# A change to a kernel

A Trainium2 kernel in Tile. Each change is traced through the code before it is run; then its result is given, and at the end why.

## The inputs

From the reference program:

~~~python
D_MODEL = 2048
BATCH = 1
SEQ = 128
DEPTH = 1
DEC_BATCH = 1
DEC_SEQ = 128
PAST_LEN = 128
GRID_W = 64
HEAD_DIM = 128
A_HEADS = 8
A_KV_HEADS = 2
A_GROUP = A_HEADS // A_KV_HEADS
A_WINDOW = 128
BLOCK = 128
B_HEADS = 8
NA_ROWS_MAX = 8
NA_COLS = 16
D_FF = 4 * D_MODEL
ROPE_THETA = 10000.0
EPS = 1e-6
NEG = -1e30
Q_BLOCK = 128
A_Q = A_HEADS * HEAD_DIM
A_KV = A_KV_HEADS * HEAD_DIM
B_QKV = B_HEADS * HEAD_DIM
SPLIT_POINTS = (A_Q, A_Q + A_KV, A_Q + 2 * A_KV, A_Q + 2 * A_KV + B_QKV,
                A_Q + 2 * A_KV + 2 * B_QKV, A_Q + 2 * A_KV + 3 * B_QKV,
                A_Q + 2 * A_KV + 3 * B_QKV + D_MODEL)
IN_WIDTH = A_Q + 2 * A_KV + 3 * B_QKV + 2 * D_MODEL
SCALE = HEAD_DIM ** -0.5
kernel_name = "hybrid_dit_window_gqa_natten_prefix_step"
_drawn_inputs = setup_inputs
def setup_inputs(seed: int = 0) -> dict:
    key = jax.random.key(seed)
    ks = jax.random.split(key, 24)
    f32 = jnp.float32
    def nrm(k, shape, scale):
        return jax.random.normal(k, shape, f32) * scale
    return {
        "x_prompt": nrm(ks[0], (BATCH, SEQ, D_MODEL), 1.0),
        "x_sample": nrm(ks[1], (DEC_BATCH, DEC_SEQ, D_MODEL), 1.0),
        "cache_a_k": nrm(ks[2], (DEC_BATCH, DEPTH, PAST_LEN, A_KV_HEADS, HEAD_DIM), 1.0),
        "cache_a_v": nrm(ks[3], (DEC_BATCH, DEPTH, PAST_LEN, A_KV_HEADS, HEAD_DIM), 1.0),
        "cache_b_k": nrm(ks[4], (DEC_BATCH, DEPTH, PAST_LEN, B_HEADS, HEAD_DIM), 1.0),
        "cache_b_v": nrm(ks[5], (DEC_BATCH, DEPTH, PAST_LEN, B_HEADS, HEAD_DIM), 1.0),
        "c": nrm(ks[6], (DEC_BATCH, D_MODEL), 1.0),
        "c_ctx": nrm(ks[7], (D_MODEL,), 1.0),
        "norm1_w": 1.0 + nrm(ks[8], (DEPTH, D_MODEL), 0.01),
        "norm2_w": 1.0 + nrm(ks[9], (DEPTH, D_MODEL), 0.01),
        "w_ada": nrm(ks[10], (DEPTH, D_MODEL, 6 * D_MODEL), D_MODEL ** -0.5),
        "b_ada": nrm(ks[11], (DEPTH, 6 * D_MODEL), 0.01),
        "w_in": nrm(ks[12], (DEPTH, D_MODEL, IN_WIDTH), D_MODEL ** -0.5),
        "q_norm_a": 1.0 + nrm(ks[13], (DEPTH, HEAD_DIM), 0.01),
        "k_norm_a": 1.0 + nrm(ks[14], (DEPTH, HEAD_DIM), 0.01),
        "q_norm_b": 1.0 + nrm(ks[15], (DEPTH, HEAD_DIM), 0.01),
        "k_norm_b": 1.0 + nrm(ks[16], (DEPTH, HEAD_DIM), 0.01),
        "sink_a": nrm(ks[17], (DEPTH, A_HEADS), 0.5),
        "rpb_b": nrm(ks[18], (DEPTH, B_HEADS, 2 * NA_ROWS_MAX - 1, 2 * NA_COLS - 1), 0.1),
        "w_br_a": nrm(ks[19], (DEPTH, A_Q, D_MODEL), A_Q ** -0.5),
        "w_br_b": nrm(ks[20], (DEPTH, B_QKV, D_MODEL), B_QKV ** -0.5),
        "w_out": nrm(ks[21], (DEPTH, D_MODEL, D_MODEL), D_MODEL ** -0.5),
        "w_up": nrm(ks[22], (DEPTH, D_MODEL, D_FF), D_MODEL ** -0.5),
        "w_down": nrm(ks[23], (DEPTH, D_FF, D_MODEL), D_FF ** -0.5),
    }
def setup_inputs(seed=0):
    import zlib
    import numpy as np
    out = dict(_drawn_inputs(seed))
    spreads = {}
    factors = {'cache_a_k': 2.736,
     'norm1_w': 6.395,
     'norm2_w': 32.191,
     'b_ada': 3.235,
     'q_norm_a': 8.0,
     'k_norm_a': 5.731,
     'q_norm_b': 8.0,
     'k_norm_b': 5.521,
     'sink_a': 8.0,
     'rpb_b': 8.0,
     'cache_a_v': 8.0,
     'cache_b_k': 8.0,
     'cache_b_v': 8.0}
    for name, (base, spread) in spreads.items():
        noise = np.random.default_rng([zlib.crc32(name.encode()), seed]).standard_normal(out[name].shape)
        drawn = base * np.exp(spread * noise) if base else spread * noise
        out[name] = __import__('jax').numpy.asarray(drawn.astype(out[name].dtype))
    for name, factor in factors.items():
        out[name] = (out[name] * factor).astype(out[name].dtype)
    return out
~~~

## The kernel

This version passes the check below. Parts that the changes do not touch are left out, as marked.

~~~python
from contextlib import ExitStack
import numpy as np
import concourse.bass as bass
import concourse.tile as tile
from concourse import mybir
from concourse._compat import with_exitstack
from concourse.masks import make_identity
F32 = mybir.dt.float32
F32R = mybir.dt.float32r
BF16 = mybir.dt.bfloat16
AF = mybir.ActivationFunctionType
OP = mybir.AluOpType
AX = mybir.AxisListType
P = 128
D = 2048
KC = D // P
HD = 128
NH = 8
GRID_W = 64
NA_COLS = 16
DFF = 8192
EPS = 1e-6
NEG = -1e30
SCALE = HD ** -0.5
GEN = 48
JOB_GAP = 5
JOB_AT = (0, 1, 3, 6, 8)
POST_AT = {("kvA", 0): -3, ("qA", 0): 0, ("qA", 1): 3, ("kB", 0): 6, ("qB", 0): 9, ("kB", 1): 13, ("qB", 1): 17}
LA = 4
T_AT = (4, 4)
PREP_IN = (4, 6)
LA_OUT = {3: 3, 4: 2, 5: 2, 6: 2, 7: 2, 8: 2}
RL = 4
SS_AT = (56,60,64,68,136,140,146,150)
FB_DVE = 8
DOT_RATE = ((44, 0.5), (52, 1.15), (72, 0.6), (88, 1.4), (112, 1.0), (120, 1.45), (152, 0.95), (168, 1.1))
DOT_G2 = 8, 3.2
PIECES = [[2 * i, 2 * i + 1] for i in range(8)]
CHUNKS = [2, 2, 2, 4, 6]
ADA_AT = [None, 3, 11, 18, 23, 29, 34, 39]
XS_AT = {1: 6, 2: 15, 3: 26}
COL = {"qA": 0, "kvA": 1024, "qB": 1536, "kB": 2560, "vB": 3584, "gA": 4608, "gB": 6656}
@with_exitstack
def tile_hybrid_step(ctx: ExitStack, tc: tile.TileContext, a):
    nc = tc.nc
    ctx.enter_context(tc.manual_schedule())
    cp = ctx.enter_context(tc.tile_pool(name="consts", bufs=1))
    gp = ctx.enter_context(tc.tile_pool(name="gen", bufs=GEN))
    sp = ctx.enter_context(tc.tile_pool(name="small", bufs=6))
    pacc = ctx.enter_context(tc.tile_pool(name="pacc", bufs=4, space=bass.MemoryType.PSUM))
    paux = ctx.enter_context(tc.tile_pool(name="paux", bufs=4, space=bass.MemoryType.PSUM))
    act, dve, pe, pool, sync = nc.scalar, nc.vector, nc.tensor, nc.gpsimd, nc.sync
    def G(name, dt=F32):
        return gp.tile([P, 1024], dt, name=name, tag="g")
    def SM(n, name):
        return sp.tile([P, 32], F32, name=name, tag="s", bufs=14)[:, :n]
    def bank(name, pool_=None):
        return (pool_ or paux).tile([P, 512], F32, name=name, tag="b")
    def copy(out, in_):
        act.activation(out, in_, AF.Copy)
    def split(hi, lo, full):
        copy(hi, full)
        dve.tensor_tensor(lo, full, hi.bitcast(F32), op=OP.subtract)
    cols = cp.tile([P, 164], F32, name="cols")
    act.dma_start(cols, a["cols"])
    xnT = [G(f"xnT{g}").rearrange("p (k s t) -> p k s t", k=4, s=2) for g in range(4)]
    for g in range(4):
# ... lines 68 to 72 left out
    dve.memset(wm, 0.0)
    ps_warm = bank("ps_warm", pacc)
    def warm(n):
        for _ in range(n):
            pe.matmul(ps_warm, wm[:, 0:P], wm, start=True, stop=True)
    onef = cp.tile([P, P], F32, name="onef")
    dve.memset(onef, 1.0)
    pw = cp.tile([P, 64], F32, name="pw")
    pool.memset(pw, -0.5)
    cpad = cp.tile([P, KC, 32], F32, name="cpad")
    pool.memset(cpad, 0.0)
    ident = cp.tile([P, P], F32, name="ident")
    make_identity(nc, ident)
    inv = cp.tile([P, 1], F32, name="inv")
    pool.memset(inv, 1.0 / (32 * D))
    first = SM(1, "first")
    act.activation(first, pw[:, 0:1], AF.Sigmoid)
    def rsqrt(out, in_, add):
        n = in_.shape[-1]
        t = SM(n, "rs")
        pool.tensor_scalar(t, in_, add, None, op0=OP.add)
        pool.tensor_tensor(out, t, pw[:, :n], op=OP.pow)
    warm(9)
    ps_ss = bank("ps_ss")
    def square_x(g):
        sq = G("sq")
        full = xnT[g].rearrange("p k s t -> p (k s t)")
        act.activation(sq[:, 0:512], full[:, 0:512], AF.Square)
        dve.tensor_tensor(sq[:, 512:1024], full[:, 512:1024], full[:, 512:1024], op=OP.mult)
        for k in range(4):
            pe.matmul(ps_ss[32 * k:32 * k + 32, 0:256], onef[:, 0:32], sq[:, 256 * k:256 * k + 256],
                      start=g == 0, stop=g == 3, tile_position=(0, 32 * k))
    square_x(0)
    sg = SM(32, "sg")
    act.activation(sg, cols[:, 0:32], AF.Sigmoid)
    dve.tensor_tensor(cpad[:, :, 0:2].rearrange("p k s -> p s k"),
                      cols[:, 0:32].rearrange("p (s k) -> p s k", s=2),
# ... lines 110 to 114 left out
    rt = cp.tile([P, 512], F32, name="rt")
    rD, rB = rt[:, 0:256].rearrange("p (s t) -> p s t", s=2), rt[:, 256:512]
    def stat_tok():
        ss = sp.tile([P, 512], F32, name="ss", tag="S", bufs=2)[:, 0:256]
        copy(ss, ps_ss[:, 0:256])
        for s in range(2):
            pe.matmul(ps_ss[:, 256 + s:257 + s], ss[:, s * P:s * P + P], inv, start=True, stop=True)
        dve.tensor_scalar(r, ps_ss[:, 256:258], EPS, None, op0=OP.add)
        pool.tensor_tensor(r, r, pw[:, 0:2], op=OP.pow)
        for s in range(2):
            dve.tensor_scalar(rD[:, s, :], ident, r[:, s:s + 1], None, op0=OP.mult)
    def stat_all():
        ps_r = bank("ps_r")[:, 0:256]
        pe.matmul(ps_r, onef, rD.rearrange("p s t -> p (s t)"), start=True, stop=True)
        copy(rB, ps_r)
    def x_scale(g, k0=0, k1=4):
        v = xnT[g][:, k0:k1].rearrange("p k s t -> p k (s t)")
        dve.tensor_tensor(v, v, rB.unsqueeze(1).to_broadcast([P, k1 - k0, 256]), op=OP.mult)
    def wsrc(w, k0, c0):
        return w[k0 // 2, c0 // 512]
    wsteps = []
    cal = {}
    def at(i, fn):
        cal.setdefault(i, []).append(fn)
    pre = {}
    loads = []
    def load_at(i, fn):
        loads.append((i, len(loads), fn))
    def add_step(src, mm, key, half=0):
        st = {"half": half, "mm": mm, "key": key, "i": len(wsteps)}
        wsteps.append(st)
        def load():
            st["raw"] = G("raw")
            sync.dma_start(st["raw"], src)
        load_at(st["i"] - LA, load)
    def add_w(w, k0, c0, mm, key):
        for half in range(2):
            add_step(wsrc(w, k0 + 2 * half, c0), mm, key, half)
    def prep_hi(st):
        st["hi"] = G("wH", F32R)
        copy(st["hi"], st["raw"])
    def prep_lo(st, k):
        if k == 0:
            st["lo"] = G("wL", F32R)
        c = slice(512 * k, 512 * k + 512)
        dve.tensor_tensor(st["lo"][:, c], st["raw"][:, c], st["hi"].bitcast(F32)[:, c], op=OP.subtract)
    def prep(st):
        if "hi" not in st:
            prep_hi(st)
        if "lo" not in st:
            st["lo"] = G("wL", F32R)
            dve.tensor_tensor(st["lo"], st["raw"], st["hi"].bitcast(F32), op=OP.subtract)
        st.pop("raw")
        st["hl"] = tuple(st.pop(n).rearrange("p (k n) -> p k n", k=2) for n in ("hi", "lo"))
    prep_next = [0]
    def prep_to(end):
        while prep_next[0] < min(len(wsteps), end):
            prep(wsteps[prep_next[0]])
            prep_next[0] += 1
    la_at = {}
    def run():
        loads.sort(key=lambda x: x[:2])
        for st in wsteps:
            while loads and loads[0][0] <= st["i"] + RL:
                loads.pop(0)[2]()
            for j in sorted(j for j in pre if j <= st["i"]):
                for fn in pre.pop(j):
                    fn()
            prep_to(st["i"] + la_at.get(st["i"], LA) + 1)
            st["mm"](st)
            st["hl"] = None
            for fn in cal.pop(st["i"], []):
                fn()
    def mm3(acc, stat, st, first, last, order=(0, 1)):
        wh, wl = st["hl"]
        for k in range(2):
            kk = 2 * st["half"] + k
            for tb in order:
                sh, sl = stat(kk, tb)
                f, l = first and k == 0, last and k == 1
                pe.matmul(acc[tb], sh, wh[:, k, :], start=f, stop=False)
                pe.matmul(acc[tb], sh, wl[:, k, :], start=False, stop=False)
                pe.matmul(acc[tb], sl, wh[:, k, :], start=False, stop=l)
    def pair_load(box, nsub, fb):
        for q in range(4):
            box[fb, q] = G("araw")
            sync.dma_start(box[fb, q], a["w_pair"][nsub, fb][:, 1024 * q:1024 * q + 1024])
    def pair_mm_q(box, j, fb, q):
        if j == 0 and q == 0:
            box["ps"] = bank("ps_ada")
        raw = box.pop((fb, q)).rearrange("p (k n) -> p k n", k=4)
        for k in range(4):
            pe.matmul(box["ps"][32 * k:32 * k + 32, 256 * j:256 * j + 256], cpad[:, 4 * q + k, :], raw[:, k, :],
                      start=j == 0 and q == 0, stop=j == 1 and q == 3, tile_position=(0, 32 * k))
    def pair_mm(box, j, fb):
        for q in range(4):
            pair_mm_q(box, j, fb, q)
    def ada_evac(box, n=512):
        box["S"] = sp.tile([P, 512], F32, name="S", tag="S", bufs=2)
        copy(box["S"][:, 0:n], box.pop("ps")[:, 0:n])
    mod = {}
    def ada_cols(box, nsub, k0, nk):
        shT, scT = mod[nsub]
        ps = bank("ps_sel")
        for i in range(2 * nk):
            pe.transpose(ps[:, i * P:(i + 1) * P], box["S"][:, i * P:(i + 1) * P], ident)
        ks = slice(k0, k0 + nk)
        t = SM(4 * nk, "t")
        dve.tensor_reduce(t.rearrange("p (i m) -> p i m", m=2),
                          ps[:, 0:2 * nk * P].rearrange("p (i j m) -> p i m j", j=4, m=32)[:, :, 0:2, :],
                          axis=AX.X, op=OP.add)
        tv = t.rearrange("p (k w s) -> p w k s", w=2, s=2)
        for w, dst in ((1, scT), (0, shT)):
            b = baT[:, 3 * nsub + w, ks].unsqueeze(2).to_broadcast([P, nk, 2])
            dve.tensor_tensor(dst[:, ks, :], tv[:, w], b, op=OP.add)
        dve.scalar_tensor_tensor(scT[:, ks, :], scT[:, ks, :], 1.0,
                                 nwT[:, nsub, ks].unsqueeze(2).to_broadcast([P, nk, 2]), op0=OP.add, op1=OP.mult)
    for n in range(2):
        mod[n] = (cp.tile([P, KC, 2], F32, name=f"shT{n}"), cp.tile([P, KC, 2], F32, name=f"scT{n}"))
    hH, hL = [None] * 4, [None] * 4
    def make_h(k0, nk):
        shT, scT = mod[0]
        g = k0 // 4
        if k0 % 4 == 0:
            hH[g], hL[g] = (G(f"h{x}{g}", F32R).rearrange("p (k s t) -> p k s t", k=4, s=2) for x in "HL")
        for kk in range(k0, k0 + nk):
            for s in range(2):
                v = xnT[g][:, kk % 4, s, :]
                if s:
                    dve.tensor_scalar(v, v, scT[:, kk, s:s + 1], shT[:, kk, s:s + 1], op0=OP.mult, op1=OP.add)
                else:
                    act.activation(v, v, AF.Identity, scale=scT[:, kk, s:s + 1], bias=shT[:, kk, s:s + 1])
    def split_h(k0, nk):
        g, ks = k0 // 4, slice(k0 % 4, k0 % 4 + nk)
        split(hH[g][:, ks], hL[g][:, ks], xnT[g][:, ks])
    def h_stat(g):
        return lambda kk, tb: (hH[g][:, kk, tb, :], hL[g][:, kk, tb, :])
    w_in = a["w_in"]
    first_units = [("qA", 0), ("qA", 1), ("kvA", 0), ("qB", 0), ("qB", 1), ("kB", 0), ("kB", 1), ("vB", 0), ("vB", 1)]
    late_units = []
    nf = len(first_units)
    units = {}
    def start_steps(u, k0, nk):
        box = {}
        def mm(st, kt):
            if kt == 0:
                box["acc"] = [bank("acc", pacc) for _ in range(2)]
            acc = box["acc"]
            wh, wl = st["hl"]
            last = kt + 2 == nk
            for k in range(2):
                g, kg = divmod(k0 + kt + k, 4)
                for tb in range(2):
                    sh, sl = hH[g][:, kg, tb, :], hL[g][:, kg, tb, :]
                    pe.matmul(acc[tb], sh, wh[:, k, :], start=kt == 0 and k == 0, stop=False)
                    pe.matmul(acc[tb], sh, wl[:, k, :], start=False, stop=False)
                    pe.matmul(acc[tb], sl, wh[:, k, :], start=False, stop=last and k == 1)
            if not last:
                return
            if k0 == 0:
                units[u] = G(f"u_{u[0]}{u[1]}").rearrange("p (s n) -> p s n", s=2)
            for tb in range(2):
                if k0 == 0:
                    copy(units[u][:, tb, :], acc[tb])
                else:
                    dve.tensor_tensor(units[u][:, tb, :], units[u][:, tb, :], acc[tb], op=OP.add)
            box.clear()
        for kt in range(0, nk, 2):
            add_step(wsrc(w_in, k0 + kt, COL[u[0]] + 512 * u[1]), lambda st, kt=kt: mm(st, kt), u)
    def pre_at(i, fn):
        pre.setdefault(i, []).append(fn)
    def mod_pair(f):
        box, k0 = {}, 2 * f
# ... lines 288 to 310 left out
        at(i, lambda g=g: x_scale(g))
    k0 = 0
    for nk in CHUNKS:
        for u in first_units:
            start_steps(u, k0, nk)
        k0 += nk
    def unit(w, c0, ktiles, stat, evac, key, order="both"):
        box = {}
        n = len(ktiles)
        for j, k0 in enumerate(ktiles):
            def mm(st, j=j):
                if j == 0 and st["half"] == 0:
                    box["acc"] = [bank("acc", pacc) for _ in range(2)]
                mm3(box["acc"], stat(j), st, j == 0 and st["half"] == 0, j == n - 1 and st["half"] == 1)
                if j == n - 1 and st["half"] == 1:
                    evac(box["acc"])
            add_w(w, k0, c0, mm, key)
    def unit_raw(u):
        def evac(acc):
            units[u] = G(f"u_{u[0]}{u[1]}").rearrange("p (s n) -> p s n", s=2)
            for tb in range(2):
                copy(units[u][:, tb, :], acc[tb])
        return evac
# ... lines 334 to 337 left out
    def unit_gate(u):
        def evac(acc):
            gates[u] = G(f"g_{u[0]}{u[1]}").rearrange("p (s n) -> p s n", s=2)
            for tb in range(2):
                act.activation(gates[u][:, tb, :], acc[tb], AF.Sigmoid if u in direct else AF.Copy)
        return evac
    direct = {("gA", 2), ("gA", 3)}
    for u in [("gB", n) for n in range(4)] + [("gA", n) for n in range(4)]:
        unit(w_in, COL[u[0]] + 512 * u[1], [0, 4, 8, 12], h_stat, unit_gate(u), u)
    def end_of(key):
        return max(st["i"] for st in wsteps if st["key"] == key)
    K2 = {}
    def load_consts():
        rc = G("rope")[:, 0:256].rearrange("p (a b c) -> p a b c", a=2, b=4)
        sync.dma_start(rc.rearrange("p a b c -> p (a b c)"), a["rope"])
        wb = cp.tile([P, 3, HD], F32, name="wb")
# ... lines 354 to 365 left out
        sk = cp.tile([P, 2, NH], F32, name="sink")
# ... lines 367 to 392 left out
    T = {}
    qk = {}
    def qk_stat(u, nh):
        raw = units[u]
        sq = G("sq").rearrange("p (s h d) -> p s h d", s=2, d=HD)[:, :, 0:nh, :]
        for s in range(2):
            act.activation(sq[:, s].rearrange("p h d -> p (h d)"), raw[:, s, 0:nh * HD], AF.Square)
        ssq, r = SM(2 * nh, "ssq"), SM(2 * nh, "rq")
        dve.tensor_reduce(ssq.rearrange("p (s h) -> p s h", s=2), sq, axis=AX.X, op=OP.add)
        rsqrt(r, ssq, HD * EPS)
        qk[u] = sq, r
    def qk_apply(u, nh):
        name, raw = u[0], units[u]
# ... lines 406 to 441 left out
    def v_out(u):
        pool.dma_start(a["new_b_v"][0, 0, :, 4 * u[1]:4 * u[1] + 4, :].rearrange("t h d -> t (h d)"), units[u][:, 0, :])
# ... lines 444 to 448 left out
        at(i, lambda u=u, nh=nh: qk_stat(u, nh))
# ... lines 450 to 455 left out
        st = {}
        nb = 1 + s
        nk = P * nb
        def kT(h, b):
            if mix == "A":
                return T["kvA", 0][:, s, g, :] if b == 0 else K2["kTcA"][:, g, :]
            return T["kB", g][:, s, h, :] if b == 0 else K2["kTcB"][:, 4 * g + h, :]
        def v(h, b):
            if mix == "A":
                return units["kvA", 0][:, s, 256 + g * P:256 + (g + 1) * P] if b == 0 else K2["ca"][:, 1, g, :]
            return units["vB", g][:, s, h * P:(h + 1) * P] if b == 0 else K2["cbv"][:, 4 * g + h, :]
        def scores():
            q = T["q" + mix, g]
            st["S"] = []
            for i in range(nb):
                st["S"].append(bank("ps_S"))
            hb = 4 // nb
            for h in range(4):
                for b in range(nb):
                    o = ((h % hb) * nb + b) * P
                    pe.matmul(st["S"][h // hb][:, o:o + P], q[:, s, h, :], kT(h, b), start=True, stop=True)
# ... lines 477 to 506 left out
        def normalise():
            den, prob = st["den"], st["P"]
            if mix == "A":
                dve.tensor_tensor(den, den, st["es"], op=OP.add)
            rd = SM(4, "rd")
            dve.reciprocal(rd, den)
            dve.tensor_tensor(prob[:, :, 0:nk], prob[:, :, 0:nk], rd.unsqueeze(2).to_broadcast([P, 4, nk]), op=OP.mult)
        def probs_T():
            st["PT"] = G("probT").rearrange("p (b h q) -> p b h q", b=2, h=4)
            for b in range(nb):
                ps = bank("ps_PT")
                for h in range(4):
                    pe.transpose(ps[:, h * P:(h + 1) * P], st["P"][:, h, b * P:(b + 1) * P], ident)
                copy(st["PT"][:, b].rearrange("p h q -> p (h q)"), ps)
# ... lines 521 to 543 left out
    def sigmoids():
        for u in gates:
            if u not in direct:
                t = gates[u].rearrange("p s n -> p (s n)")
                act.activation(t, t, AF.Sigmoid)
# ... lines 549 to 552 left out
    mt = {}
    def tT(src, hi, lo):
        for s in range(2):
            ps = bank("ps_T")
            for k in range(4):
                pe.transpose(ps[:, k * P:(k + 1) * P], src[:, s, k * P:(k + 1) * P], ident)
            psv = ps.rearrange("p (k t) -> p k t", k=4)
            copy(hi[:, :, s, :], psv)
            dve.tensor_tensor(lo[:, :, s, :], psv, hi[:, :, s, :].bitcast(F32), op=OP.subtract)
    def HL(name):
        return [G(name + x, F32R).rearrange("p (k s t) -> p k s t", k=4, s=2) for x in "HL"]
    def br_unit(n):
        def evac_a(acc):
            for s in range(2):
                dve.tensor_tensor(gates["gA", n][:, s, :], gates["gA", n][:, s, :], acc[s], op=OP.mult)
        def evac_b(acc):
            gb = gates.pop(("gB", n))
            ga = gates.pop(("gA", n))
            for s in range(2):
                dve.tensor_tensor(gb[:, s, :], gb[:, s, :], acc[s], op=OP.mult)
                dve.tensor_tensor(ga[:, s, :], ga[:, s, :], gb[:, s, :], op=OP.add)
            mt[n] = ga
        def stat(mix):
            return lambda j: (lambda kk, tb: (oH[mix, j][:, kk, tb, :], oL[mix, j][:, kk, tb, :]))
        unit(a["w_br_a"], 512 * n, [0, 4], stat("A"), evac_a, ("ya", n))
        unit(a["w_br_b"], 512 * n, [0, 4], stat("B"), evac_b, ("yb", n))
        def trans():
            mH[n], mL[n] = HL(f"m{n}")
            tT(mt.pop(n), mH[n], mL[n])
# ... lines 582 to 588 left out
    def load_x(n):
        x1[n] = G(f"x1_{n}").rearrange("p (s n) -> p s n", s=2)
        for s in range(2):
            sync.dma_start(x1[n][:, s, :], xin[s][:, n * 512:(n + 1) * 512])
    ssq2 = cp.tile([P, 2, 4], F32, name="ssq2")
    def resid(which, acc, n, s):
        t = sp.tile([P, 512], F32, name="t", tag="S", bufs=2)
        dve.tensor_tensor(t, gbc[which, n][:, s, :], acc, op=OP.mult)
        dve.tensor_tensor(x1[n][:, s, :], x1[n][:, s, :], t, op=OP.add)
    def square_sum(n, s):
        t = sp.tile([P, 512], F32, name="t", tag="S", bufs=2)
        act.activation(t, x1[n][:, s, :], AF.Square, accum_out=ssq2[:, s, n:n + 1])
    def m_stat(j):
        return lambda kk, tb: (mH[j][:, kk, tb, :], mL[j][:, kk, tb, :])
# ... lines 603 to 605 left out
    def out_unit(n):
        def evac(acc):
            for s in range(2):
                resid("g1", acc[s], n, s)
                square_sum(n, s)
        unit(a["w_out"], 512 * n, [0, 4, 8, 12], m_stat, evac, ("out", n))
    def split_unit(w, c0, stat, evac_s, key, mid):
        box = {"hl": []}
        tiles = [{} for _ in range(4)]
        def pass_s(s, at_k):
            for j in range(8):
                st = box["hl"][j]
                for k in range(2):
                    kk = 2 * (j % 2) + k
                    sh, sl = stat(j // 2)(kk, s)
                    pe.matmul(box["acc"][s], sh, st[0][:, k, :], start=j == 0 and k == 0, stop=False)
                    pe.matmul(box["acc"][s], sh, st[1][:, k, :], start=False, stop=False)
                    pe.matmul(box["acc"][s], sl, st[0][:, k, :], start=False, stop=j == 7 and k == 1)
                for fn in at_k.get(j, []):
                    fn()
            evac_s(box["acc"][s], s)
        for j in range(4):
            def mm(st, j=j):
                jj = 2 * j + st["half"]
                if jj == 0:
                    box["acc"] = [bank("acc", pacc) for _ in range(2)]
                box["hl"].append(st["hl"])
                stt = st["hl"]
                for k in range(2):
                    kk = 2 * st["half"] + k
                    sh, sl = stat(j)(kk, 0)
                    pe.matmul(box["acc"][0], sh, stt[0][:, k, :], start=jj == 0 and k == 0, stop=False)
                    pe.matmul(box["acc"][0], sh, stt[1][:, k, :], start=False, stop=False)
                    pe.matmul(box["acc"][0], sl, stt[0][:, k, :], start=False, stop=jj == 7 and k == 1)
                for fn in mid.get((0, jj), []):
                    fn()
                if jj == 7:
                    evac_s(box["acc"][0], 0)
                    pass_s(1, {i: mid.get((1, i), []) for i in range(8)})
                    box.clear()
            add_w(w, 4 * j, c0, mm, key)
    for n in range(3):
        out_unit(n)
    h2f, h2H, h2L = {}, {}, {}
    def norm2(s):
        sst, ms, r = SM(1, "ss"), SM(1, "ms"), SM(1, "r")
        dve.tensor_reduce(sst, ssq2[:, s, :], axis=AX.X, op=OP.add)
        dve.tensor_scalar(ms, sst, 1.0 / D, None, op0=OP.mult)
        rsqrt(r, ms, EPS)
        prep_to(end_of(("out", 3)) + 1 + PREP_IN[s])
        for n in range(4):
            if n not in h2f:
                h2f[n] = G(f"h2f{n}").rearrange("p (s n) -> p s n", s=2)
            if n % 2:
                act.activation(h2f[n][:, s, :], x1[n][:, s, :], AF.Copy, scale=r)
            else:
                dve.tensor_scalar(h2f[n][:, s, :], x1[n][:, s, :], r, None, op0=OP.mult)
    def norm2_T(s, g):
        shT, scT = mod[1]
        if g not in h2H:
            h2H[g], h2L[g] = HL(f"h2{g}")
        ps = bank("ps_h2")
        for k in range(4):
            pe.transpose(ps[:, k * P:(k + 1) * P], h2f[g][:, s, k * P:(k + 1) * P], ident)
        full = h2f[g][:, s, :].rearrange("p (k t) -> p k t", k=4)
        for k in range(4):
            kk = 4 * g + k
            if g % 2:
                dve.tensor_scalar(full[:, k, :], ps[:, k * P:(k + 1) * P], scT[:, kk, s:s + 1], shT[:, kk, s:s + 1],
                                  op0=OP.mult, op1=OP.add)
            else:
                act.activation(full[:, k, :], ps[:, k * P:(k + 1) * P], AF.Identity,
                               scale=scT[:, kk, s:s + 1], bias=shT[:, kk, s:s + 1])
    def norm2_split(s, g):
        split(h2H[g][:, :, s, :], h2L[g][:, :, s, :], h2f[g][:, s, :].rearrange("p (k t) -> p k t", k=4))
    def norm2_at(p, s):
        T, S = (lambda g: lambda: norm2_T(s, g)), (lambda g: lambda: norm2_split(s, g))
        j = T_AT[s]
        return {(p, j): [T(0), T(1), S(0)], (p, j + 1): [T(2), T(3), S(1)], (p, j + 2): [S(2), S(3)]}
    def evac_out3(acc, s):
        resid("g1", acc, 3, s)
        square_sum(3, s)
        norm2(s)
    split_unit(a["w_out"], 512 * 3, m_stat, evac_out3, ("out", 3), norm2_at(1, 0))
    aH, aL = {}, {}
    up_r = {}
    def h2_stat(j):
        return lambda kk, tb: (h2H[j][:, kk, tb, :], h2L[j][:, kk, tb, :])
    def up_evac(n, acc, s):
        if n not in up_r:
            up_r[n] = G(f"up{n}").rearrange("p (s n) -> p s n", s=2)
        act.activation(up_r[n][:, s, :], acc, AF.Relu)
        act.activation(up_r[n][:, s, :], up_r[n][:, s, :], AF.Square)
    def up_T(n):
        aH[n], aL[n] = HL(f"a{n}")
        tT(up_r.pop(n), aH[n], aL[n])
    def up_unit(n):
        w, c0 = a["w_up"], 512 * n
        if n == 0:
            split_unit(w, c0, h2_stat, lambda acc, s: up_evac(0, acc, s), ("up", 0), norm2_at(0, 1))
        else:
            unit(w, c0, [0, 4, 8, 12], h2_stat,
                 lambda acc: [up_evac(n, acc[s], s) for s in range(2)], ("up", n))
        at(end_of(("up", n)) + 2, lambda: up_T(n))
    def last_unit(w, c0, ktiles, stat, evac_s, key):
        box = {"hl": {}}
        n = 2 * len(ktiles)
        def mms(q, tb):
            wh, wl = box["hl"][q]
            for k in range(2):
                sh, sl = stat(q // 2)(2 * (q % 2) + k, tb)
                pe.matmul(box["acc"][tb], sh, wh[:, k, :], start=q == 0 and k == 0, stop=False)
                pe.matmul(box["acc"][tb], sh, wl[:, k, :], start=False, stop=False)
                pe.matmul(box["acc"][tb], sl, wh[:, k, :], start=False, stop=q == n - 1 and k == 1)
        for j, k0 in enumerate(ktiles):
            def mm(st, j=j):
                q = 2 * j + st["half"]
                if q == 0:
                    box["acc"] = [bank("acc", pacc) for _ in range(2)]
                box["hl"][q] = st["hl"]
                mms(q, 0)
                if q < n - 2:
                    mms(q, 1)
                if q == n - 1:
                    evac_s(box["acc"], 0)
                    mms(q - 1, 1)
                    mms(q, 1)
                    evac_s(box["acc"], 1)
                    box.clear()
            add_w(w, k0, c0, mm, key)
    dsum = {}
    last = len(PIECES) - 1
    def gate_sum(n):
        d = dsum.pop(n)
        for s in range(2):
            dve.tensor_tensor(d[:, s, :], d[:, s, :], gbc["g2", n][:, s, :], op=OP.mult)
            dve.tensor_tensor(x1[n][:, s, :], x1[n][:, s, :], d[:, s, :], op=OP.add)
    def out_s(acc, n, s):
        resid("g2", acc[s], n, s)
        out = a["y_prompt"] if s == 0 else a["y_sample"]
        sync.dma_start(out[0][:, n * 512:(n + 1) * 512], x1[n][:, s, :])
    def down_unit(p, n):
        def evac(acc):
            if p == 0:
                dsum[n] = G(f"dsum{n}").rearrange("p (s n) -> p s n", s=2)
            for s in range(2):
                if p == last:
                    out_s(acc, n, s)
                elif p == 0:
                    copy(dsum[n][:, s, :], acc[s])
                else:
                    dve.tensor_tensor(dsum[n][:, s, :], dsum[n][:, s, :], acc[s], op=OP.add)
        def stat(j):
            return lambda kk, tb: (aH[PIECES[p][j]][:, kk, tb, :], aL[PIECES[p][j]][:, kk, tb, :])
        if p == last and n == 3:
            last_unit(a["w_down"], 512 * n, [4 * j for j in PIECES[p]], stat, lambda acc, s: out_s(acc, n, s), ("down", p, n))
            return
        unit(a["w_down"], 512 * n, [4 * j for j in PIECES[p]], stat, evac, ("down", p, n))
        if p == last - 1:
            at(end_of(("down", p, n)) + 3, lambda: gate_sum(n))
    for n in PIECES[0]:
        up_unit(n)
    for p in range(len(PIECES)):
        nxt = PIECES[p + 1] if p + 1 < len(PIECES) else []
        for n in nxt[:1]:
            up_unit(n)
        for n in range(4):
            down_unit(p, n)
        for n in nxt[1:]:
            up_unit(n)
    def ex(i, fn):
        extra.setdefault(i, []).append(fn)
    extra = {}
    dp = ctx.enter_context(tc.tile_pool(name="dram", bufs=1, space=bass.MemoryType.DRAM))
    gcol = {n: cp.tile([P, 2, KC], F32, name=f"gc_{n}") for n in ("g1", "g2")}
    cB = {}
    def load_cond(h, tag):
        for s in range(2):
            cB[s, h, tag] = G(f"cB{s}")
            sync.dma_start(cB[s, h, tag], a["crow"][s:s + 1, 1024 * h:1024 * h + 1024].partition_broadcast(P))
    def silu_cond(s, h, tag):
        t, c = G("sgB"), cB[s, h, tag]
        act.activation(t, c, AF.Sigmoid)
        dve.tensor_tensor(c, c, t, op=OP.mult)
    def dot_load(box, job, h):
        which, fb = job
        box["raw"] = G("aT")
        src = a["w_gT"][which == "g2", fb, h] if which in gcol else a["w_adaT"][which, fb - FB_DVE, h]
        sync.dma_start(box["raw"], src)
    def dot(box, job, h, s, tag):
        which, fb = job
        if which in gcol:
            dst, part = gcol[which][:, s, fb:fb + 1], 2 + 3 * (which == "g2")
        else:
            dst, part = mod[1][which][:, fb, s:s + 1], 3 + which
        out = box["raw"] if s else sp.tile([P, 1024], BF16, name="junk", tag="S", bufs=2)
        dve.tensor_tensor_reduce(out, box["raw"], cB[s, h, tag], 1.0, dst if h else baT[:, part, fb:fb + 1],
                                 OP.mult, OP.add, dst)
    def dot_end():
        scT = mod[1][1][:, FB_DVE:KC, :]
        nw = nwT[:, 1, FB_DVE:KC].unsqueeze(2).to_broadcast([P, KC - FB_DVE, 2])
        dve.scalar_tensor_tensor(scT, scT, 1.0, nw, op0=OP.add, op1=OP.mult)
    grow = {}
    def gate_rows(which):
        ps = bank("ps_gr")
        pe.transpose(ps[0:2 * KC, 0:P], gcol[which].rearrange("p s k -> p (s k)"), ident)
        row = sp.tile([P, 512], F32, name="grow", tag="S", bufs=2)[0:2 * KC, 0:P]
        copy(row, ps[0:2 * KC, 0:P])
        grow[which] = dp.tile([2 * KC, P], F32, name=f"gr_{which}")
        sync.dma_start(grow[which], row)
    def gate_bc(which, n):
        gbc[which, n] = G(f"{which}_{n}").rearrange("p (s n) -> p s n", s=2)
        rows = grow[which].rearrange("(s k) f -> s (k f)", s=2)
        for s in range(2):
            sync.dma_start(gbc[which, n][:, s, :], rows[s:s + 1, 512 * n:512 * n + 512].partition_broadcast(P))
    def place(jobs, i0, rate, end):
        out, credit, i = [], 0.0, i0
        for job in jobs:
            while credit < 2.45:
                credit += [r for j, r in rate if j <= i][-1]
                i += 1
            credit -= 2.45
            out.append((i, job))
        assert i < end, (i, end)
        return out
    def dots(jobs, tag):
        for h in range(2):
            i0 = min(i for i, (job, hh) in jobs if hh == h)
            load_at(i0 - 5, lambda h=h: load_cond(h, tag))
            for s in range(2):
                ex(i0 - 3 + s, lambda s=s, h=h: silu_cond(s, h, tag))
        for i, (job, h) in jobs:
            box = {}
            load_at(i - 2, lambda box=box, job=job, h=h: dot_load(box, job, h))
            for s in range(2):
                ex(i + s, lambda box=box, job=job, h=h, s=s: dot(box, job, h, s, tag))
    g1 = [("g1", fb) for fb in range(KC)]
    ss = [(w, fb) for fb in range(FB_DVE, KC) for w in range(2)]
    placed = place([(j, 0) for j in g1 + ss] + [(j, 1) for j in g1 + ss], DOT_RATE[0][0], DOT_RATE, end_of(("out", 2)))
    dots(placed, "a")
    ex(placed[-1][0] + 2, dot_end)
    i = 2 + max(i for i, (job, h) in placed if job[0] == "g1")
    assert i + 6 < end_of(("out", 0)), i
    ex(i, lambda: gate_rows("g1"))
    for n in range(4):
        load_at(max(i + 6, end_of(("out", n)) - 6), lambda n=n: gate_bc("g1", n))
    for c in range(FB_DVE // 2):
        box = {}
        for j in range(2):
            i = SS_AT[2 * c + j]
            load_at(i, lambda box=box, c=c, j=j: pair_load(box, 1, 2 * c + j))
            ex(i, lambda box=box, c=c, j=j: pair_mm(box, j, 2 * c + j))
        ex(i, lambda box=box: ada_evac(box))
        ex(i + 1, lambda box=box, c=c: ada_cols(box, 1, 2 * c, 2))
    assert i + 1 <= end_of(("out", 2)), (i, end_of(("out", 2)))
    i0 = end_of(("up", 2)) + DOT_G2[0]
    g2 = [(i0 + int(DOT_G2[1] * n), (("g2", n % KC), n // KC)) for n in range(2 * KC)]
    dots(g2, "b")
    i = g2[-1][0] + 2
    ex(i, lambda: gate_rows("g2"))
    for n in range(4):
        e = end_of(("down", last - 1, n))
        assert i + 6 < e
        load_at(e - 6, lambda n=n: gate_bc("g2", n))
    e = end_of(("out", 3))
    for i in range(88, 120):
        la_at[i] = 3
    for i, v in LA_OUT.items():
        la_at[e + i] = v
    for i, fns in extra.items():
        cal[i] = fns + cal.get(i, [])
    run()
    assert not cal and not pre, (sorted(cal), sorted(pre))
_INS = ["x_prompt", "x_sample", "cache_a_k", "cache_a_v", "cache_b_k", "cache_b_v", "c", "c_ctx", "norm1_w", "norm2_w",
        "w_ada", "b_ada", "w_in", "q_norm_a", "k_norm_a", "q_norm_b", "k_norm_b", "sink_a", "rpb_b", "w_br_a", "w_br_b",
        "w_out", "w_up", "w_down"]
_OUTS = [("y_prompt", (1, 128, 2048)), ("y_sample", (1, 128, 2048)), ("new_a_k", (1, 1, 128, 2, 128)),
         ("new_a_v", (1, 1, 128, 2, 128)), ("new_b_k", (1, 1, 128, 8, 128)), ("new_b_v", (1, 1, 128, 8, 128))]
def _rope_table():
    n = HD // 4
    pos = np.arange(128)
    inv = np.float32(10000.0) ** (-np.arange(n, dtype=np.float32) / np.float32(n))
    out = np.zeros((128, 2, 4, n), np.float32)
    for i, p in enumerate((pos // GRID_W, pos % GRID_W)):
        ang = p.astype(np.float32)[:, None] * inv
        out[:, 0, 2 * i] = out[:, 0, 2 * i + 1] = np.cos(ang)
        out[:, 1, 2 * i], out[:, 1, 2 * i + 1] = -np.sin(ang), np.sin(ang)
    return out.reshape(128, 2 * HD)
def _layout(x):
    def tiles(w, n=512):
        k, m = w.shape
        return w.reshape(k // 256, 2, P, m // n, n).transpose(0, 3, 2, 1, 4).reshape(k // 256, m // n, P, 2 * n)
    out = {n: x[n] for n in ("x_prompt", "x_sample", "b_ada", "q_norm_a", "k_norm_a", "q_norm_b", "k_norm_b", "sink_a",
                             "cache_a_v", "cache_b_v")}
    for n in ("w_in", "w_br_a", "w_br_b", "w_out", "w_up", "w_down"):
        out[n] = tiles(x[n][0])
    out["xT"] = np.stack([x["x_prompt"][0], x["x_sample"][0]]).reshape(2, P, 4, 4, P).transpose(2, 4, 3, 0, 1).reshape(4, P, 1024)
    rows = np.concatenate([x["c_ctx"], x["c"][0], x["b_ada"][0], x["norm1_w"][0], x["norm2_w"][0]]
                          + [x[n][0] for n in ("q_norm_a", "k_norm_a", "q_norm_b", "k_norm_b")])
    out["cols"] = rows.reshape(164, P).T
    ada = x["w_ada"][0]
    pairs = []
    for p in (0, 3):
        w = ada[:, p * D:(p + 2) * D].reshape(KC, P, 2, KC, P)
        pairs.append(w.transpose(3, 1, 0, 2, 4).reshape(KC, P, KC * 2 * P))
    out["w_pair"] = np.stack(pairs)
    def rows_of(part, f0):
        w = ada[:, part * D + f0 * P:(part + 1) * D]
        return w.reshape(2, 1024, KC - f0, P).transpose(2, 0, 3, 1)
    out["w_adaT"] = np.stack([rows_of(p, FB_DVE) for p in (3, 4)])
    out["w_gT"] = np.stack([rows_of(p, 0) for p in (2, 5)])
    out["crow"] = np.stack([x["c_ctx"], x["c"][0]])
    out["cache_a_kT"] = x["cache_a_k"][0, 0].transpose(2, 1, 0)
    out["cache_b_kT"] = x["cache_b_k"][0, 0].transpose(2, 1, 0)
    q, k = np.arange(P)[:, None], np.arange(P)[None, :]
    rpb = x["rpb_b"][0]
    dr = k // GRID_W - q // GRID_W + rpb.shape[1] // 2
    dc = np.clip(k % GRID_W - q % GRID_W + rpb.shape[2] // 2, 0, rpb.shape[2] - 1)
    out["rpb_qk"] = rpb[:, dr, dc].transpose(1, 0, 2).reshape(P, NH * P)
    return {n: np.ascontiguousarray(v) for n, v in out.items()}
def kernel(**inputs):
    import concourse.bacc as bacc
    from concourse.bass_utils import run_bass_kernel_spmd
    nc = bacc.Bacc("TRN2", target_bir_lowering=False, num_devices=1)
    arrays, aps = {}, {}
    given = _layout({n: np.asarray(inputs[n]) for n in _INS})
    given["rope"] = _rope_table()
    for n, v in given.items():
        arrays[f"in_{n}"] = v
        aps[n] = nc.dram_tensor(f"in_{n}", v.shape, mybir.dt.from_np(v.dtype), kind="ExternalInput").ap()
    for n, shape in _OUTS:
        aps[n] = nc.dram_tensor(f"out_{n}", shape, F32, kind="ExternalOutput").ap()
    with tile.TileContext(nc) as tc:
        tile_hybrid_step(tc, aps)
    r = run_bass_kernel_spmd(nc, [arrays], core_ids=[0])
    return tuple(r.results[0][f"out_{n}"] for n, _ in _OUTS)
~~~

## The check

Each version is built for the chip and then run in the instruction-level simulator with its race detector on. The run must end, and the outputs must be finite and agree with the reference within bounds. A version can fail by a data race, a semaphore race, a deadlock, NaN or inf, wrong values, a read of memory that it has not written, or a refusal by the build. The simulator fills memory that was never written with NaN and refuses most reads of bytes that still belong to an earlier tile. Tile gives a tile its slot at its first write; tiles of one tag take their slots in the order in which the code first writes them, while other ready work may be reordered; a deadlock over slots is found when the kernel is built.

## Change 1, to the kernel above

~~~diff
--- before.py
+++ after.py
@@ -36,6 +36,9 @@
 DOT_RATE = ((44, 0.5), (52, 1.15), (72, 0.6), (88, 1.4), (112, 1.0), (120, 1.45), (152, 0.95), (168, 1.1))
 DOT_G2 = 8, 3.2
 PIECES = [[2 * i, 2 * i + 1] for i in range(8)]
+FAST = {}
+NFAST, T_PAIR = 5, (10, 12)
+LA_MLP = 2
 CHUNKS = [2, 2, 2, 4, 6]
 ADA_AT = [None, 3, 11, 18, 23, 29, 34, 39]
 XS_AT = {1: 6, 2: 15, 3: 26}
@@ -159,6 +162,9 @@
         c = slice(512 * k, 512 * k + 512)
         dve.tensor_tensor(st["lo"][:, c], st["raw"][:, c], st["hi"].bitcast(F32)[:, c], op=OP.subtract)
     def prep(st):
+        if "prep" in st:
+            st.pop("prep")()
+            return
         if "hi" not in st:
             prep_hi(st)
         if "lo" not in st:
@@ -183,6 +189,7 @@
             prep_to(st["i"] + la_at.get(st["i"], LA) + 1)
             st["mm"](st)
             st["hl"] = None
+            st["mm"] = None
             for fn in cal.pop(st["i"], []):
                 fn()
     def mm3(acc, stat, st, first, last, order=(0, 1)):
@@ -733,6 +740,117 @@
                     evac_s(box["acc"], 1)
                     box.clear()
             add_w(w, k0, c0, mm, key)
+    sH, sL = {}, {}
+    def fast_stat(g):
+        h = h2f[g].rearrange("p s (q k t) -> p s q k t", q=2, k=2)
+        a11, a12, a21, a22 = (h[:, s, :, k, :] for s in range(2) for k in range(2))
+        full = G("sfull")
+        t = full.rearrange("p (c q t) -> p c q t", c=4, q=2)
+        sH[g], sL[g] = (G(f"s{x}{g}", F32R) for x in "HL")
+        dve.tensor_tensor(t[:, 0], a21, a22, op=OP.subtract)
+        dve.tensor_tensor(t[:, 1], t[:, 0], a11, op=OP.subtract)
+        dve.tensor_tensor(t[:, 2], a11, a21, op=OP.subtract)
+        dve.tensor_tensor(t[:, 3], a12, t[:, 1], op=OP.add)
+        split(sH[g], sL[g], full)
+        sH[g], sL[g] = (x.rearrange("p (c q t) -> p c q t", c=4, q=2) for x in (sH[g], sL[g]))
+    def up_pair(p):
+        n0, n1 = PIECES[p]
+        w, box, key = a["w_up"], {}, ("up", n0)
+        fast = FAST[p]
+        def mm(name, stat, hi, lo, l, finish=()):
+            acc, f = box[name], name not in box["begun"]
+            box["begun"].add(name)
+            pe.matmul(acc, stat[0], hi, start=f, stop=False)
+            pe.matmul(acc, stat[0], lo, start=False, stop=False)
+            pe.matmul(acc, stat[1], hi, start=False, stop=l)
+        def x(j, k, s):
+            g, kk = j // 2, 2 * (j % 2) + k
+            return h2H[g][:, kk, s, :], h2L[g][:, kk, s, :]
+        def sc(j, c):
+            return sH[j // 2][:, c, j % 2, :], sL[j // 2][:, c, j % 2, :]
+        def open_banks():
+            box["begun"] = set()
+            for name in ("Q1", "Q2", "Q6", "Q7"):
+                box[name] = bank(name, pacc)
+            for name in ("Q3", "Q4", "Q5") + (("Z",) if len(fast) < 8 else ()):
+                box[name] = bank(name)
+        order = sorted(range(8), key=lambda i: i)
+        kinds = [i in fast for i in order]
+        assert kinds[0] and kinds[-1]
+        jf = iter(range(NFAST))
+        js = iter(range(NFAST, 8))
+        nf = 0
+        for pos, is_fast in enumerate(kinds):
+            end = pos == 7
+            if not is_fast:
+                j = next(js)
+                for i, (n, names) in enumerate(((n0, ("Q2", "Q4")), (n1, ("Q3", "Z")))):
+                    lastz = not any(not k for k in kinds[pos + 1:])
+                    def plain(st, j=j, names=names, lastz=lastz):
+                        wh, wl = st["hl"]
+                        for k in range(2):
+                            for s in range(2):
+                                mm(names[s], x(j, k, s), wh[:, k, :], wl[:, k, :], names[s] == "Z" and lastz and k == 1)
+                    add_step(wsrc(w, 2 * j, 512 * n), plain, key)
+                continue
+            j = next(jf)
+            b = {}
+            def prep_x(b=b):
+                b["XH"] = G("XH", F32R)
+                copy(b["XH"], b["x"]["raw"])
+            def prep_y(b=b):
+                X, Y = b["x"].pop("raw"), b["y"].pop("raw")
+                b["YB"], b["XL"] = G("YB", F32R), G("XL", F32R)
+                b["tH"], b["tL"], b["uH"], b["uL"] = (G(n, F32R) for n in ("tH", "tL", "uH", "uL"))
+                t = G("t13")
+                copy(b["YB"][:, 0:512], Y[:, 512:1024])
+                dve.tensor_tensor(t.rearrange("p (a n) -> p a n", a=2), X.rearrange("p (a n) -> p a n", a=2),
+                                  Y[:, 0:512].unsqueeze(1).to_broadcast([P, 2, 512]), op=OP.add)
+                copy(b["tH"], t)
+                dve.tensor_tensor(Y[:, 0:512], t[:, 0:512], X[:, 512:1024], op=OP.add)
+                dve.tensor_tensor(b["YB"][:, 512:1024], Y[:, 512:1024], b["YB"][:, 0:512].bitcast(F32), op=OP.subtract)
+                dve.tensor_tensor(Y[:, 512:1024], Y[:, 0:512], Y[:, 512:1024], op=OP.add)
+                copy(b["uH"], Y)
+                dve.tensor_tensor(b["XL"], X, b["XH"].bitcast(F32), op=OP.subtract)
+                dve.tensor_tensor(b["tL"], t, b["tH"].bitcast(F32), op=OP.subtract)
+                dve.tensor_tensor(b["uL"], Y, b["uH"].bitcast(F32), op=OP.subtract)
+            def mm_x(st, b=b, j=j, pos=pos, end=end):
+                if pos == 0:
+                    open_banks()
+                mm("Q1", x(j, 0, 0), b["XH"][:, 0:512], b["XL"][:, 0:512], end)
+                if not end:
+                    mm("Q3", sc(j, 3), b["XH"][:, 512:1024], b["XL"][:, 512:1024], False)
+            def mm_y(st, b=b, j=j, end=end):
+                u0, u1 = (G(f"up{n}").rearrange("p (s n) -> p s n", s=2) for n in (n0, n1)) if end else (None, None)
+                if end:
+                    copy(u0[:, 0, :], box["Q1"])
+                lo, hi = slice(0, 512), slice(512, 1024)
+                todo = [("Q6", sc(j, 1), b["uH"][:, lo], b["uL"][:, lo]), ("Q2", x(j, 1, 0), b["YB"][:, lo], b["YB"][:, hi]),
+                        ("Q7", sc(j, 2), b["tH"][:, hi], b["tL"][:, hi]), ("Q4", x(j, 1, 1), b["uH"][:, hi], b["uL"][:, hi]),
+                        ("Q5", sc(j, 0), b["tH"][:, lo], b["tL"][:, lo])]
+                if end:
+                    todo.append(("Q3", sc(j, 3), b["XH"][:, hi], b["XL"][:, hi]))
+                add, sub = OP.add, OP.subtract
+                post = {"Q6": [(u1[:, 0, :], u0[:, 0, :], "Q6", add)], "Q2": [(u0[:, 0, :], u0[:, 0, :], "Q2", add)],
+                        "Q7": [(u1[:, 1, :], u1[:, 0, :], "Q7", add)], "Q4": [(u0[:, 1, :], u1[:, 1, :], "Q4", add)],
+                        "Q5": [(u1[:, 0, :], "Q5", u1[:, 0, :], sub), (u1[:, 1, :], "Q5", u1[:, 1, :], sub)]
+                        + ([(u1[:, 1, :], u1[:, 1, :], "Z", add)] if "Z" in box else []),
+                        "Q3": [(u1[:, 0, :], u1[:, 0, :], "Q3", add)]} if end else {}
+                for name, stat, h, l in todo:
+                    mm(name, stat, h, l, end)
+                    for out, i0, i1, op in post.get(name, []):
+                        dve.tensor_tensor(out, *(box[v] if isinstance(v, str) else v for v in (i0, i1)), op=op)
+                b.clear()
+                if end:
+                    for n, u in ((n0, u0), (n1, u1)):
+                        up_r[n] = u
+                        for f in (AF.Relu, AF.Square):
+                            act.activation(u.rearrange("p s n -> p (s n)"), u.rearrange("p s n -> p (s n)"), f)
+                    box.clear()
+            for i, (nm, pf, mf) in enumerate((("x", prep_x, mm_x), ("y", prep_y, mm_y))):
+                add_step(a["w_upF"][p - 1, j, i], mf, key)
+                b[nm] = wsteps[-1]
+                wsteps[-1]["prep"] = pf
     dsum = {}
     last = len(PIECES) - 1
     def gate_sum(n):
@@ -765,14 +883,18 @@
             at(end_of(("down", p, n)) + 3, lambda: gate_sum(n))
     for n in PIECES[0]:
         up_unit(n)
+    for g in range((NFAST + 1) // 2):
+        at(end_of(("up", 0)) + 1 + g, lambda g=g: fast_stat(g))
     for p in range(len(PIECES)):
-        nxt = PIECES[p + 1] if p + 1 < len(PIECES) else []
-        for n in nxt[:1]:
-            up_unit(n)
+        if p < last and p + 1 not in FAST:
+            for n in PIECES[p + 1]:
+                up_unit(n)
+        elif p < last:
+            up_pair(p + 1)
+            for n, i in zip(PIECES[p + 1], T_PAIR):
+                at(len(wsteps) + i, lambda n=n: up_T(n))
         for n in range(4):
             down_unit(p, n)
-        for n in nxt[1:]:
-            up_unit(n)
     def ex(i, fn):
         extra.setdefault(i, []).append(fn)
     extra = {}
@@ -858,7 +980,7 @@
         ex(i, lambda box=box: ada_evac(box))
         ex(i + 1, lambda box=box, c=c: ada_cols(box, 1, 2 * c, 2))
     assert i + 1 <= end_of(("out", 2)), (i, end_of(("out", 2)))
-    i0 = end_of(("up", 2)) + DOT_G2[0]
+    i0 = end_of(("up", 1)) + DOT_G2[0]
     g2 = [(i0 + int(DOT_G2[1] * n), (("g2", n % KC), n // KC)) for n in range(2 * KC)]
     dots(g2, "b")
     i = g2[-1][0] + 2
@@ -870,6 +992,8 @@
     e = end_of(("out", 3))
     for i in range(88, 120):
         la_at[i] = 3
+    for i in range(end_of(("up", 1)), len(wsteps)):
+        la_at[i] = LA_MLP
     for i, v in LA_OUT.items():
         la_at[e + i] = v
     for i, fns in extra.items():
@@ -899,6 +1023,10 @@
                              "cache_a_v", "cache_b_v")}
     for n in ("w_in", "w_br_a", "w_br_b", "w_out", "w_up", "w_down"):
         out[n] = tiles(x[n][0])
+    wu = x["w_up"][0].reshape(8, 2, P, 8, 2, 512)
+    wu = wu[:NFAST, :, :, 1:]
+    f = [np.concatenate([wu[:, 0, :, :, 0], wu[:, 1, :, :, 1]], -1), np.concatenate([wu[:, 0, :, :, 1], wu[:, 1, :, :, 0]], -1)]
+    out["w_upF"] = np.stack(f, 0).transpose(3, 1, 0, 2, 4)
     out["xT"] = np.stack([x["x_prompt"][0], x["x_sample"][0]]).reshape(2, P, 4, 4, P).transpose(2, 4, 3, 0, 1).reshape(4, P, 1024)
     rows = np.concatenate([x["c_ctx"], x["c"][0], x["b_ada"][0], x["norm1_w"][0], x["norm2_w"][0]]
                           + [x[n][0] for n in ("q_norm_a", "k_norm_a", "q_norm_b", "k_norm_b")])
~~~

### Trace

1. The diff, hunk by hunk.
   - Constants: `FAST = {}`, `NFAST, T_PAIR = 5, (10, 12)`, `LA_MLP = 2`.
   - `prep`: an early return when the step carries a `"prep"` key.
   - `run`: `st["mm"] = None` after the call.
   - New `fast_stat(g)`: reads `h2f[g]`, makes three tiles of tag "g" (`sfull`, `sH`, `sL`).
   - New `up_pair(p)`: seven PSUM banks or more, many "g" tiles, DRAM input `w_upF`.
   - Loop over pieces: three `fast_stat` calls registered with `at`; both up units of piece p+1 now precede the down units of piece p.
   - g2 dots start from `end_of(("up", 1))` rather than `("up", 2)`.
   - `la_at` becomes 2 from the end of up 1 on.
   - `_layout`: new array `w_upF`.

2. Which new code runs? `FAST` is an empty dict and nothing printed adds to it. `if p < last and p + 1 not in FAST` is therefore true for p = 0..6, and at p = 7 `elif p < last` is false. `up_pair` is defined but never called, so its banks, `Z`, the `post` table and `T_PAIR` never come into play. `"prep" in st` is never true, since only `up_pair` sets that key. Keys stay `("up", n)` for every n, so each `end_of` finds its steps.

3. Does `st["mm"] = None` break a later use? `run` visits each step once, and `end_of` uses only `key` and `i`. The loads hold their own closure over `st["raw"]`. Nothing printed calls `mm` twice.

4. `fast_stat` does run, for g = 0, 1, 2. With e = end of out 3, up 0 is steps e+1..e+8, so the calls come at e+9, e+10, e+11.
   - Who writes `h2f[g]`? `norm2(s)` creates it and `norm2_T(s, g)` overwrites it in place; for s = 1 this sits in `norm2_at(0, 1)`, at jj 4 and 5 of up 0, i.e. e+5 and e+6. Both s halves are written before e+9.
   - Shapes: `h2f[g]` is [128, 2, 512]; with q=2, k=2, t is 128. The four generator items are (s,k) = (0,0),(0,1),(1,0),(1,1), each [128, 2, 128]. `t` is [128, 4, 2, 128], and `t[:, c]` matches. All four quarters of `full` are written before `split` reads it; `t[:, 1]` reads `t[:, 0]`, and `t[:, 3]` reads `t[:, 1]`, in that order. Tile puts in the waits.
   - Legality: VectorE subtract and add on fp32 in SBUF, both inputs starting at partition 0, so the different-quadrant hang the Trainium skill describes for VectorE does not arise. `split` writes F32R as elsewhere.
   - `sH` and `sL` are not read afterwards, so no output depends on them; their release follows their last accessor.

5. Does the new order of up and down hold its data? `up_T(n)` comes at `end_of(("up", n)) + 2`. For p = 0: up 2, up 3 are e+17..e+32, down(0, n) e+33..e+48. `up_T(1)` is at e+18, well before down(0,0). `up_T(3)` is at e+34, and its first reader is down(1,0) at e+67. At the end, up 15 ends two steps before its `up_T(15)`, inside down(6,0), while down(7,0) starts 16 steps after up 15. Every `aH[n]` is written before it is read.

6. `gate_sum(n)` at the end of down(6, n) plus 3: down(7, 0) now directly follows down(6, 3). `gate_sum(3)` lands at the third step of down(7,0), while `x1[3]` is next touched in down(7,3). `gate_sum(0)` falls in down(6,1). No `x1` access changes order, and `dsum` has its last add before each sum.

7. Slots of tag "g", 48 of them: can the code order ever hold more? Loads run 8 steps ahead (LA 4 plus RL 4).
   - Step e+8 (up 0 split): hl of 8 steps 16, hl of 2 ahead 4, raws 6, x1 4, h2H/h2L 8, h2f 4, up_r 1: 43. The g2 dots are not yet there: i0 is e+24, and `load_cond` at i0-5 fires at e+15.
   - Step e+10 cal, LA still 4: hl 8, raws 4, x1 4, h2 8, h2f 3 or 4, up_r 1, aH/aL 2, fast_stat 3: 34. h2f living three steps longer costs nothing at the peak.
   - Later, LA 2, at prep: raws 7, hl 4, new hi and lo 2 = 13; x1 4, h2 8, a-tiles 8, up_r 1 at most, dsum 4, cB up to 4 at the change of h (`load_cond` fires about e+66), sgB 1, aT about 3: 46 as an upper sum. The up_r goes at `up_T(5)`, e+66, and sgB comes only at e+72, so the real peak is about 45. With LA 2 the weights hold less than before.
   - p = 6: up to 3 g2 tiles with cB gone, and h2's 8 slots free after up 15. It fits.

8. Does a smaller `la_at` leave a step unprepared? `prep_to(i + 2 + 1)` prepares i, i+1, i+2; when LA drops, `prep_next` is already past and the loop does nothing. The range starts at e+16, while `LA_OUT` sets e+3..e+8, so the two do not meet.

9. g2 dots: i0 = e+24, jobs to about e+123, `gate_rows("g2")` near e+125. down(6, 0) ends beyond e+200, so `assert i + 6 < e` holds. The loads of `cB` come before `silu_cond`, at i0-9 against i0-3. The tag "S" tiles (`junk`) have no competitor between out 3 and the final resid other than `grow`, which follows the dots.

10. `_layout`: 8·2·128 = 2048 and 8·2·512 = 8192, so the reshape is sound. The slice is (5,2,128,7,2,512), each half (5,128,7,512), the concat (5,128,7,1024), the stack (2,5,128,7,1024), the transpose (7,5,2,128,1024). It becomes an input that no instruction reads. `kernel` declares it like the others.

11. Weighing: the fast path is switched off by the empty `FAST`. What remains is a reorder, three side computations without readers, an earlier start of the g2 dots and a shorter lookahead. The riskiest new access is the late read of `h2f[g]` by `fast_stat`, closed by `norm2_at(0, 1)` at jj 4 and 5 of up 0, before `end_of(("up", 0)) + 1`. The tightest resource is tag "g" in the down phases, near 45 of 48. The forecast is a pass, with the slot count as the residual doubt.

Verdict before the run: it passes the check (chance of passing: 88 in 100).

### Result

The version passed the check.

## Why change 1 passed

A near version deadlocked:

~~~text
DeadlockException: Deadlock detected!
Tile ps_gr_8969 (needed by I-8970, InstMatmult from kernel.py::929) is waiting for a slot of tag 'b' of pool 'paux' (bufs=4); all of that tag's slots are held by Q3_8690, Q4_8691, Q5_8692, Z_8693.
If the tiles on a line above must be live at the same time, raise bufs= for their tag or give some of them another tag.
  line 1060, in kernel: with tile.TileContext(nc) as tc:
~~~

From that version to this one:

~~~diff
--- before.py
+++ after.py
@@ -37,6 +37,7 @@
 DOT_G2 = 8, 3.2
 PIECES = [[2 * i, 2 * i + 1] for i in range(8)]
-FAST = {p: (0, 2, 4, 6, 7) for p in range(1, 8)}
+FAST = {}
 NFAST, T_PAIR = 5, (10, 12)
+LA_MLP = 2
 CHUNKS = [2, 2, 2, 4, 6]
 ADA_AT = [None, 3, 11, 18, 23, 29, 34, 39]
@@ -886,5 +887,8 @@
         at(end_of(("up", 0)) + 1 + g, lambda g=g: fast_stat(g))
     for p in range(len(PIECES)):
-        if p < last:
+        if p < last and p + 1 not in FAST:
+            for n in PIECES[p + 1]:
+                up_unit(n)
+        elif p < last:
             up_pair(p + 1)
             for n, i in zip(PIECES[p + 1], T_PAIR):
@@ -989,4 +993,6 @@
     for i in range(88, 120):
         la_at[i] = 3
+    for i in range(end_of(("up", 1)), len(wsteps)):
+        la_at[i] = LA_MLP
     for i, v in LA_OUT.items():
         la_at[e + i] = v
~~~

The place most likely to break was `up_pair`. It opens `for name in ("Q3", "Q4", "Q5") + (("Z",) if len(fast) < 8 else ())` in `paux`, which has `bufs=4`, and empties them only in the last `mm_y`.

`FAST = {}` makes `p + 1 not in FAST` true for p = 0..6, so the pair is never emitted.

The near version's FAST had five entries per pair, so Z was opened. A pair takes 16 steps (five fast at two, three plain at two). With e the end of out 3, `gate_rows("g2")` is registered at e + 24 + int(3.2·31) + 2 = e+125. That is inside the fourth pair, e+113..e+128. Its `ps_gr` waits for a `paux` slot, while the reads that free Q3, Q4, Q5 and Z come later in the code. The message names exactly these tiles.

Here e+125 falls in up 9, whose accumulators are in `pacc`, and `paux` is used only briefly there, as by `tT`. The deciding rule is the four-slot count together with the written order that `tc.manual_schedule()` fixes on each engine, from the code and the message. The build failed, so nothing reached a chip. The shorter lookahead changes no bank.

The trace in hindsight. The forecast was right, and step 2 decided it: the empty FAST keeps the pair's banks out of the program. Step 7 has four slips, none harmful. "h2f living three steps longer" is four: the last split reads fall at e+5, e+6 and e+7, the new reads at e+9, e+10 and e+11. "h2f 3 or 4" at e+10 is two, since tile 0 was last read at e+9 and tile 3 at e+7. "up to 3 g2 tiles" is four, because `resid("g2", acc[s], n, s)` reads each again in the last piece; that phase still fits. "h2f 4" at e+8 is three by the same last read of tile 3, so the 43 there is 42. The upper sums 46 and 45 hold up, and the pass settles the slot doubt for tag "g". No step rested on left-out lines.

To carry over. When a change adds a block that holds every slot of a PSUM tag across several steps, list the callbacks registered inside those steps that ask for the same tag, and check first whether a flag emits the block at all.
